# A change to a kernel

A Trainium2 kernel in Tile for eight cores. Each change is traced through the code before it is run; then its result is given, and at the end why.

## The inputs

From the reference program:

~~~python
D_MODEL = 1024
BATCH = 1
SEQ = 512
DEPTH = 1
N_HEADS = 8
HEAD_DIM = 128
GDN_WIDTH = N_HEADS * HEAD_DIM
SC_WIDTH = D_MODEL
CONV_W = 3
CHUNK = 64
D_FF = 4 * D_MODEL
LN_EPS = 1e-5
RMS_EPS = 1e-6
L2_EPS = 1e-6
DEEPNORM_ALPHA = (2 * DEPTH) ** 0.25
DEEPNORM_BETA = (8 * DEPTH) ** -0.25
IN_SPLITS = (3 * GDN_WIDTH,
             GDN_WIDTH,
             2 * N_HEADS,
             2 * N_HEADS,
             SC_WIDTH,
             SC_WIDTH,
             SC_WIDTH,
             D_MODEL,
             D_MODEL)
IN_COLS = sum(IN_SPLITS)
kernel_name = 'hybrid_gdn_shortconv_deepnorm_encoder'
_drawn_inputs = setup_float32
def setup_float32(seed: int = 0) -> dict:
    key = jax.random.key(0)
    ks = jax.random.split(key, 20)
    f32 = jnp.float32
    nrm = lambda k, shape, s: jax.random.normal(k, shape, f32) * s
    x = jax.random.normal(ks[0], (BATCH, SEQ, D_MODEL), f32)
    w_in = nrm(ks[1], (DEPTH, D_MODEL, IN_COLS), D_MODEL ** -0.5)
    conv_qkv = nrm(ks[2], (DEPTH, CONV_W, 3 * GDN_WIDTH), CONV_W ** -0.5)
    a_log = jnp.log(jax.random.uniform(ks[3], (DEPTH, 2, N_HEADS), f32, 1.0, 16.0))
    dt = jnp.exp(jax.random.uniform(ks[4], (DEPTH, 2, N_HEADS), f32,
                                    math_log(1e-3), math_log(1e-1)))
    dt_bias = dt + jnp.log(-jnp.expm1(-dt))
    gdn_norm_w = 1.0 + nrm(ks[5], (DEPTH, HEAD_DIM), 0.02)
    w_o_gdn = nrm(ks[6], (DEPTH, GDN_WIDTH, D_MODEL), GDN_WIDTH ** -0.5)
    conv_sc = nrm(ks[7], (DEPTH, CONV_W, SC_WIDTH), CONV_W ** -0.5)
    w_o_sc = nrm(ks[8], (DEPTH, SC_WIDTH, D_MODEL), SC_WIDTH ** -0.5)
    w_out = nrm(ks[9], (DEPTH, D_MODEL, D_MODEL), DEEPNORM_BETA * D_MODEL ** -0.5)
    ln1_g = 1.0 + nrm(ks[10], (DEPTH, D_MODEL), 0.02)
    ln1_b = nrm(ks[11], (DEPTH, D_MODEL), 0.02)
    w_up = nrm(ks[12], (DEPTH, D_MODEL, D_FF), D_MODEL ** -0.5)
    b_up = nrm(ks[13], (DEPTH, D_FF), 0.02)
    w_down = nrm(ks[14], (DEPTH, D_FF, D_MODEL), DEEPNORM_BETA * D_FF ** -0.5)
    b_down = nrm(ks[15], (DEPTH, D_MODEL), 0.02)
    ln2_g = 1.0 + nrm(ks[16], (DEPTH, D_MODEL), 0.02)
    ln2_b = nrm(ks[17], (DEPTH, D_MODEL), 0.02)
    return {'x': x, 'w_in': w_in, 'conv_qkv': conv_qkv, 'a_log': a_log, 'dt_bias': dt_bias,
            'gdn_norm_w': gdn_norm_w, 'w_o_gdn': w_o_gdn, 'conv_sc': conv_sc, 'w_o_sc': w_o_sc,
            'w_out': w_out, 'ln1_g': ln1_g, 'ln1_b': ln1_b, 'w_up': w_up, 'b_up': b_up,
            'w_down': w_down, 'b_down': b_down, 'ln2_g': ln2_g, 'ln2_b': ln2_b}
def setup_float32(seed=0):
    import zlib
    import numpy as np
    out = dict(_drawn_inputs(seed))
    spreads = {}
    factors = {'gdn_norm_w': 22.599,
     'ln1_g': 2.792,
     'ln1_b': 2.751,
     'b_up': 4.773,
     'b_down': 18.726,
     'ln2_g': 8.122,
     'ln2_b': 8.191}
    for name, (base, spread) in spreads.items():
        noise = np.random.default_rng([zlib.crc32(name.encode()), seed]).standard_normal(out[name].shape)
        drawn = base * np.exp(spread * noise) if base else spread * noise
        out[name] = jnp.asarray(drawn.astype(out[name].dtype))
    for name, factor in factors.items():
        out[name] = (out[name] * factor).astype(out[name].dtype)
    return out
def setup_inputs():
    return {k: jnp.asarray(v).astype(jnp.bfloat16) for k, v in setup_float32(0).items()}
~~~

## The kernel

This version passes the check below.

~~~python
import contextlib
import numpy as np
import ml_dtypes
import concourse.bass as bass
from concourse import mybir
BF = mybir.dt.bfloat16
F32 = mybir.dt.float32
AF = mybir.ActivationFunctionType
OP = mybir.AluOpType
ALPHA = 2.0 ** 0.25
GROUPS = [list(range(8))]
AXES = ("core_a", "core_b", "hbm")
LEVELS = (2, 4, 8, 16, 32, 64)
def input_shard_spec():
    return {
        "w_up": (None, None, AXES),
        "b_up": (None, AXES),
        "w_down": (None, AXES, None),
    }
def _const_table():
    idx = np.arange(128)
    eye = np.eye(128)
    cols = []
    for d in range(2):
        bad = idx[None, :] < idx[:, None] if d == 0 else idx[None, :] > idx[:, None]
        cols.append(np.where(bad, -1e30, 0.0))
    cols.append(1.0 - eye)
    for d in range(2):
        first = (idx % 2) == 0
        near = (idx[:, None] // 2) == (idx[None, :] // 2)
        rows = first if d == 0 else ~first
        cols.append(-1.0 * (near & rows[:, None] & ~rows[None, :]))
    for d in range(2):
        for s in LEVELS:
            low = (idx // s) % 2 == 0
            f = low if d == 0 else ~low
            near = (idx[:, None] // (2 * s)) == (idx[None, :] // (2 * s))
            m = eye - (near & ~f[:, None] & f[None, :])
            cols.append(m[:, f])
    cols.append(((idx[:, None] - idx[None, :]) % 16 == 0) / 1024.0)
    cols.append((idx[:, None] == idx[None, :] // 16) * 1.0)
    return np.concatenate(cols, axis=1).astype(ml_dtypes.bfloat16)
def kernel(tc, ins, outs):
    nc = tc.nc
    V, S, G, PE = nc.vector, nc.scalar, nc.gpsimd, nc.tensor
    tab = nc.inline_tensor(_const_table(), name="tab")
    x = ins["x"][0]
    w_in = ins["w_in"][0]
    out = outs[0][0]
    with contextlib.ExitStack() as st:
        sb = st.enter_context(tc.sbuf_pool(name="sb", bufs=1))
        ps = st.enter_context(tc.psum_pool(name="ps", bufs=1))
        def T(shape, dt=BF, name=None, tag=None, bufs=1):
            if tag is None:
                return sb.tile(shape, dt, name=name)
            return sb.tile(shape, dt, name=name, tag=tag, bufs=bufs)
        cnt = [0]
        def P(tag, dt=F32, bufs=2):
            cnt[0] += 1
            shape = [128, 512] if dt == F32 else [128, 1024]
            return ps.tile(shape, dt, tag=tag, bufs=bufs, name="%s_%d" % (tag, cnt[0]))
        oA = T([128, 8, 64], name="oA")
        scA = T([128, 8, 64], name="scA")
        gA = T([128, 8, 2, 64], name="gA")
        x1A = [T([128, 8, 8, 16], name="x1A%d" % i) for i in range(4)]
        rcv = [T([128, 8, 128], name="rcv%d" % i) for i in range(4)]
        outb = [T([128, 1024], name="outb%d" % i) for i in range(4)]
        dests = [oA, scA, gA, *x1A, *rcv, *outb]
        cc = st.enter_context(
            tc.collective(replica_groups=GROUPS, shared_outs=[t[:] for t in dests], sems=len(dests))
        )
        semof = {id(t): s for t, s in zip(dests, cc.sems)}
        def send(dst, src, dst_ap=None, **kw):
            sem = semof[id(dst)]
            inc = cc.remote_dma_broadcast_einops(dst[:] if dst_ap is None else dst_ap, src, remote_sem=sem, **kw)
            cc.wait_inc(sem, inc, acquire=[dst[:]])
        st.enter_context(tc.manual_schedule())
        wm = T([128, 512], name="wm")
        V.memset(wm[:], 0.0)
        epsln = T([128, 1], F32, name="epsln")
        V.memset(epsln[:], 1e-5)
        warm = T([128, 4], F32, name="warm")
        S.activation(warm[:, 0:1], epsln[:], AF.Softplus)
        vpid = nc.vector.partition_id()
        def spin(p, n, cols=512):
            for _ in range(n):
                PE.matmul(p[:, 0:cols], lhsT=wm[:, 0:128], rhs=wm[:, 0:cols], start=True, stop=True)
        wp = P("pj")
        spin(wp, 6)
        ident = T([128, 128], name="ident")
        G.memset(ident[:], 0.0)
        G.affine_select(out=ident[:], in_=ident[:], compare_op=OP.not_equal, fill=1.0, base=0,
                        pattern=[[-1, 128]], channel_multiplier=1)
        ones32 = T([128, 128], name="ones32")
        G.memset(ones32[:], 1.0)
        tri = []
        for d in range(2):
            t = T([128, 128], name="tri%d" % d)
            sgn = 1 if d == 0 else -1
            G.affine_select(out=t[:], in_=ones32[:], compare_op=OP.is_ge, fill=0.0, base=0,
                            pattern=[[sgn, 128]], channel_multiplier=-sgn)
            tri.append(t)
        rows = T([64, 128], name="rows")
        G.memset(rows[:], 0.0)
        rms1 = T([128, 128], name="rms1")
        G.memset(rms1[:], 1.0 / 128)
        mean1 = T([128, 128], name="mean1")
        G.memset(mean1[:], 1.0 / 1024)
        onec = T([128, 1], name="onec")
        G.memset(onec[:], 1.0)
        epsq = T([128, 1], F32, name="epsq")
        G.memset(epsq[:], 128e-6 * 4e-6)
        ecst = T([128, 2], F32, name="ecst")
        G.memset(ecst[:], float(np.e))
        halfc = T([128, 4], F32, name="halfc")
        G.memset(halfc[:], 0.5)
        xrt = T([128, 4, 1024], name="xrt", tag="xr")
        xr = [xrt[:, i] for i in range(4)]
        for i in range(4):
            nc.sync.dma_start(out=xr[i], in_=x[i * 128:(i + 1) * 128, :])
        wab = T([128, 8, 32], name="wab")
        nc.sync.dma_start(out=wab[:], in_=w_in[:, 4096:4128].rearrange("(k p) c -> p k c", p=128))
        pid = nc.sync.partition_id()
        rowt = T([64, 1024], name="rowt")
        adt = T([128, 2, 16], name="adt")
        S.dma_start(out=adt[:, 0, :], in_=ins["a_log"][0:1].rearrange("o d h -> o (d h)").to_broadcast([128, 16]))
        S.dma_start(out=adt[:, 1, :], in_=ins["dt_bias"][0:1].rearrange("o d h -> o (d h)").to_broadcast([128, 16]))
        S.dma_start(out=rowt[0:9, :], in_=ins["conv_qkv"][0].rearrange("t (g c) -> (t g) c", g=3))
        S.dma_start(out=rowt[32:35, :], in_=ins["conv_sc"][0])
        rowb = T([32, 128], name="rowb")
        def load_w(name, col, width=128, n=1):
            t = T([128, 8, width], name=name, tag="w%d" % width, bufs=7 if width == 128 else 1)
            src = w_in[:, bass.ds(pid * width + col, width)].rearrange("(k p) c -> p k c", p=128)
            for h in range(n):
                ks = slice(h * 8 // n, (h + 1) * 8 // n)
                nc.sync.dma_start(out=t[:, ks, :], in_=src[:, ks, :])
            return t
        wk = load_w("wk", 1024, n=2)
        ctab = T([128, 1664], name="ctab")
        nc.sync.dma_start(out=ctab[:, 0:384], in_=tab[:, 0:384])
        wq = load_w("wq", 0)
        nc.sync.dma_start(out=ctab[:, 384:1664], in_=tab[:, 384:1664])
        wv = load_w("wv", 2048)
        nc.sync.dma_start(out=rowb[0:8, :], in_=ins["ln1_g"][0].rearrange("(k c) -> k c", k=8))
        nc.sync.dma_start(out=rowb[8:16, :], in_=ins["ln1_b"][0].rearrange("(k c) -> k c", k=8))
        nc.sync.dma_start(out=rowb[16:20, :], in_=ins["b_up"][0].rearrange("(f c) -> f c", f=4))
        nc.sync.dma_start(out=rowb[20:21, :], in_=ins["gdn_norm_w"][0:1, :])
        wz = load_w("wz", 3072)
        wg = load_w("wg", 4128 + 3072, 256)
        wscc = load_w("wscc", 4128 + 1024)
        wscx = load_w("wscx", 4128 + 2048)
        wscb = load_w("wscb", 4128)
        rq = T([8, 2, 128], name="rq")
        nc.sync.dma_start(out=rq[:, 0, :], in_=ins["ln1_b"][0].rearrange("(q c) -> q c", q=8))
        nc.sync.dma_start(out=rq[:, 1, :], in_=ins["b_down"][0].rearrange("(q c) -> q c", q=8))
        def load_big(name, src, n, tag=None):
            t = T([128, 8, 1024], name=name, tag=tag)
            v = src.rearrange("(k p) c -> p k c", p=128)
            step = 8 // n
            for i in range(n):
                nc.sync.dma_start(out=t[:, i * step:(i + 1) * step, :], in_=v[:, i * step:(i + 1) * step, :])
            return t
        wosc = load_big("wosc", ins["w_o_sc"][0], 2, tag="wb")
        wog = load_big("wog", ins["w_o_gdn"][0], 2)
        wout = load_big("wout", ins["w_out"][0], 2)
        wup = T([128, 8, 512], name="wup")
        nc.sync.dma_start(out=wup[:], in_=ins["w_up"][0].rearrange("(k p) c -> p k c", p=128))
        wdn = T([128, 4, 1024], name="wdn", tag="xr")
        nc.sync.dma_start(out=wdn[:], in_=ins["w_down"][0].rearrange("(k p) c -> p k c", p=128))
        ln2 = T([128, 2, 128], name="ln2")
        for j, nm in enumerate(("ln2_g", "ln2_b")):
            nc.sync.dma_start(out=ln2[:, j, :], in_=ins[nm][0].rearrange("(q c) -> q c", q=8).unsqueeze(1).to_broadcast([8, 16, 128]))
        big = [ctab[:, d * 128:(d + 1) * 128] for d in range(2)]
        nident = ctab[:, 256:384]
        m1 = [ctab[:, 384 + d * 128:384 + (d + 1) * 128] for d in range(2)]
        lvm = [[ctab[:, 640 + (d * 6 + l) * 64:640 + (d * 6 + l + 1) * 64] for l in range(6)] for d in range(2)]
        def bc(ap, n):
            return ap.unsqueeze(1).to_broadcast([128, n, ap.shape[-1]])
        def bl(ap, n):
            return ap.unsqueeze(2).to_broadcast([128, ap.shape[-1], n])
        def c4(ap):
            return ap.rearrange("p (c t) -> p c t", c=4)
        def mm(o, l, r, a=True, z=True, **kw):
            PE.matmul(o, lhsT=l, rhs=r, start=a, stop=z, **kw)
        def ck(c):
            return slice(c * 128, (c + 1) * 128)
        xT = T([128, 8, 512], name="xT")
        for i in range(4):
            for h, (tag, eng) in enumerate((("z", V.tensor_copy), ("u", S.copy))):
                p = P(tag, BF)
                for k in range(4):
                    PE.transpose(p[:, ck(k)], xr[i][:, ck(h * 4 + k)], ident[:])
                eng(xT[:, h * 4:h * 4 + 4, ck(i)], p[:, 0:512].rearrange("p (k t) -> p k t", k=4))
        pab = P("g")
        for c in range(4):
            for k in range(8):
                mm(pab[:, c * 32:(c + 1) * 32], xT[:, k, ck(c)], wab[:, k, :], k == 0, k == 7)
        adsel = T([128, 2], F32, name="adsel")
        V.tensor_copy(adsel[:].unsqueeze(2), adt[:, 1, :].rearrange("p (d h) -> p d h", d=2)[:, :, bass.ds(vpid, 1)])
        alsel = T([128, 2], F32, name="alsel")
        V.tensor_copy(alsel[:].unsqueeze(2), adt[:, 0, :].rearrange("p (d h) -> p d h", d=2)[:, :, bass.ds(vpid, 1)])
        aexp = T([128, 2], F32, name="aexp")
        G.tensor_tensor(aexp[:], ecst[:], alsel[:], op=OP.pow)
        V.tensor_copy(rows[0:9, :].unsqueeze(1), rowt[0:9, :].rearrange("p (h c) -> p h c", h=8)[:, bass.ds(vpid, 1), :])
        V.tensor_copy(rows[32:35, :].unsqueeze(1), rowt[32:35, :].rearrange("p (h c) -> p h c", h=8)[:, bass.ds(vpid, 1), :])
        abv = pab[:, 0:128].rearrange("p (c y h) -> p y c h", c=4, y=4)
        absel = T([128, 4, 4], F32, name="absel")
        V.tensor_copy(absel[:].unsqueeze(3), abv[:, :, :, bass.ds(vpid, 1)])
        sm = T([128, 4, 8], F32, name="sm")
        av, sp, g8, binv = (sm[:, i, :] for i in range(4))
        V.tensor_tensor(av.rearrange("p (d c) -> p d c", d=2), absel[:, 0:2, :], bl(adsel[:], 4), op=OP.add)
        eb = T([128, 8], F32, name="eb")
        V.tensor_scalar(eb[:].rearrange("p (d c) -> p d c", d=2), absel[:, 2:4, :], -1.0, 80.0, op0=OP.mult, op1=OP.min)
        S.activation(sp, av, AF.Softplus)
        S.activation(eb[:], eb[:], AF.Exp)
        ghi = T([128, 8], name="ghi")
        glo = T([128, 8], name="glo")
        V.scalar_tensor_tensor(g8.rearrange("p (d c) -> p d c", d=2), sp.rearrange("p (d c) -> p d c", d=2), -1.0,
                               bl(aexp[:], 4), op0=OP.mult, op1=OP.mult)
        V.tensor_copy(ghi[:], g8)
        V.tensor_tensor(glo[:], g8, ghi[:], op=OP.subtract)
        prow = P("g", BF)
        PE.transpose(prow[:, 0:64], rows[:], ident[0:64, 0:64])
        cw = T([128, 64], F32, name="cw")
        V.tensor_copy(cw[:], prow[:, 0:64])
        def taps(cols, name, eng=G):
            t = T([128, 3, 128], name=name)
            for j, c in enumerate(cols):
                eng.tensor_scalar(t[:, j, :], ident[:], cw[:, c:c + 1], None, op0=OP.mult)
            return t
        tk = taps((1, 4, 7), "tk", V)
        tq = taps((0, 3, 6), "tq")
        def proj(p, w, ks, off=0):
            for k in ks:
                mm(p[:], w[:, k, off:off + 128], xT[:, k, :], k == 0, k == 7)
        def conv(y, t, src):
            mm(y[:], t[:, 1, :], src[:], True, False)
            mm(y[:, 1:512], t[:, 0, :], src[:, 0:511], False, False)
            mm(y[:, 0:511], t[:, 2, :], src[:, 1:512], False, True)
        def silu2(y, r):
            th = T([128, 512], F32, name=r.name + "t", tag="ct", bufs=2)
            S.activation(th[:], y[:], AF.Tanh, scale=0.5)
            V.scalar_tensor_tensor(r[:], th[:], 1.0, y[:], op0=OP.add, op1=OP.mult)
        env = {}
        kT, qT, vT = (T([128, 512], name=n) for n in ("kT", "qT", "vT"))
        jobs, pending = [], []
        def flush():
            while pending:
                pending.pop(0)()
        def bg(n=1):
            for _ in range(n):
                if not jobs:
                    return
                dep, fn = jobs.pop(0)
                if dep:
                    flush()
                e = fn()
                if e:
                    pending.append(e)
        def add(fn, dep=False):
            jobs.append((dep, fn))
        def add_proj(w, evac, off=0):
            box = {}
            def step(j):
                if j == 0:
                    box["p"] = P("pj")
                proj(box["p"], w, (2 * j, 2 * j + 1), off)
                return (lambda: evac(box["p"])) if j == 3 else None
            return [lambda j=j: step(j) for j in range(4)]
        def raw(name):
            def evac(p):
                env[name] = T([128, 512], name=name, tag="cs", bufs=2)
                S.copy(env[name][:], p[:])
            return evac
        def j_conv(tf, name, r):
            def run():
                y = P("g")
                conv(y, tf(), env[name])
                return lambda: silu2(y, r)
            return run
        def j_tok(srcT, name, scale=None):
            def run():
                p = P("g", BF)
                for c in range(4):
                    PE.transpose(p[:, ck(c)], srcT[:, ck(c)], ident[:])
                def evac():
                    t = env[name] = T([128, 4, 128], name=name)
                    if scale is None:
                        S.copy(t[:], c4(p[:, 0:512]))
                    else:
                        V.tensor_tensor(t[:], c4(p[:, 0:512]), bl(scale(), 128), op=OP.mult)
                return evac
            return run
        def j_keys():
            run = j_tok(kT, "ktok")()
            def evac():
                run()
                srt = env["srt"] = T([128, 4], F32, name="srt")
                G.tensor_tensor(srt[:], ssp[:], halfc[:], op=OP.pow)
                G.tensor_tensor(srt[:], srt[:], halfc[:], op=OP.mult)
                for nm, row in (("ke", 0), ("kd", 1)):
                    env[nm] = []
                    for d in range(2):
                        t = T([128, 4, 128], name="%s%d" % (nm, d))
                        lo = (1 if nm == "ke" else 0) if d == 0 else (0 if nm == "ke" else 1)
                        G.tensor_tensor(t[:, lo:lo + 3], env["ktok"][:, lo:lo + 3], bl(egx[:, row, d * 4 + lo:d * 4 + lo + 3], 128), op=OP.mult)
                        env[nm].append(t)
                dg, dgl = env["dg"], env["dgl"] = [], []
                for d in range(2):
                    t = T([128, 2, 128], name="dgl%d" % d)
                    for i in range(2):
                        G.tensor_scalar(t[:, i, :], ident[:], egx[:, 2, d * 4 + 1 + i:d * 4 + 2 + i], None, op0=OP.mult)
                    dgl.append(t)
                for d in range(2):
                    t = T([128, 4, 128], name="dg%d" % d)
                    lo = 1 - d
                    G.tensor_tensor(t[:, lo:lo + 3], bc(ident[:], 3), bl(egx[:, 0, d * 4 + lo:d * 4 + lo + 3], 128), op=OP.mult)
                    dg.append(t)
            return evac
        def j_att():
            pa = P("g")
            for c in range(4):
                mm(pa[:, ck(c)], kT[:, ck(c)], qT[:, ck(c)])
            def evac():
                env["AT"] = []
                att = T([128, 4, 128], name="att")
                S.copy(att[:], c4(pa[:]))
                for d in range(2):
                    t = T([128, 4, 128], name="AT%d" % d)
                    G.tensor_tensor(t[:], att[:], dti[d][:], op=OP.mult)
                    env["AT"].append(t)
                q2 = env["q2"] = T([128, 512], name="q2")
                S.activation(q2[:], qT[:], AF.Square, scale=0.128)
            return evac
        def e_z(pz):
            zt = T([128, 512], F32, name="zt", tag="ct", bufs=2)
            S.activation(zt[:], pz[:], AF.Tanh, scale=0.5)
            zz = T([128, 512], F32, name="zz", tag="ct", bufs=2)
            S.activation(zz[:], pz[:], AF.Copy, scale=env["nwh"][:])
            zg = env["zg"] = T([128, 512], name="zg")
            G.tensor_scalar(zt[:], zt[:], 1.0, None, op0=OP.add)
            G.tensor_tensor(zg[:], zt[:], zz[:], op=OP.mult)
        def e_scc(p):
            env["scc"] = T([128, 512], name="scc")
            S.copy(env["scc"][:], p[:])
        def e_scx(p):
            env["prod"] = T([128, 512], name="prod")
            V.tensor_tensor(env["prod"][:], p[:], env["scc"][:], op=OP.mult)
            sc_conv()
        def sc_conv():
            prod = env["prod"]
            scy, yl, yr = (T([128, 512], F32, name=n) for n in ("scy", "scyl", "scyr"))
            G.tensor_scalar(scy[:], prod[:], cw[:, 33:34], None, op0=OP.mult)
            G.tensor_scalar(yl[:, 1:512], prod[:, 0:511], cw[:, 32:33], None, op0=OP.mult)
            G.tensor_scalar(yr[:, 0:511], prod[:, 1:512], cw[:, 34:35], None, op0=OP.mult)
            G.tensor_tensor(scy[:, 1:512], scy[:, 1:512], yl[:, 1:512], op=OP.add)
            G.tensor_tensor(scy[:, 0:511], scy[:, 0:511], yr[:, 0:511], op=OP.add)
            env["scy"] = scy
        def e_scb(p):
            scT = T([128, 512], name="scT")
            V.tensor_tensor(scT[:], p[:], env["scy"][:], op=OP.mult)
            send(scA, scT[:], rearrange="R p (g S a) -> S p R (g a)", sizes={"g": 4, "a": 16})
        def e_gate(b):
            def evac(p):
                if b == 0:
                    env["gs"], env["gt"] = T([128, 2, 512], name="gs"), T([128, 2, 512], name="gt")
                gs, gt = env["gs"], env["gt"]
                S.activation(gt[:, b, :], p[:], AF.Tanh, scale=0.5)
                V.tensor_scalar(gs[:, b, :], gt[:, b, :], 0.5, 0.5, op0=OP.mult, op1=OP.add)
                if b:
                    send(gA, gs[:].rearrange("p b t -> p (b t)"), dst_ap=gA[:].rearrange("p r b t -> p r (b t)"),
                         rearrange="R p (g S a) -> S p R (g a)", sizes={"g": 8, "a": 16})
            return evac
        def f_small():
            prow = P("g", BF)
            PE.transpose(prow[:, 0:21], rowb[0:21, :], ident[0:21, 0:21])
            cb = T([128, 21], F32, name="cb")
            V.tensor_copy(cb[:], prow[:, 0:21])
            nwh = T([128, 1], F32, name="nwh")
            V.tensor_scalar(nwh[:], cb[:, 20:21], 0.5, None, op0=OP.mult)
            b1c = T([128, 8], name="b1c")
            V.tensor_copy(b1c[:], cb[:, 8:16])
            xmy = T([128, 8, 64], name="xmy")
            V.tensor_copy(xmy[:].rearrange("p k (g a) -> p (k g) a", g=4).unsqueeze(2),
                          xT[:].rearrange("p k (g s a) -> p (k g) s a", g=4, a=16)[:, :, bass.ds(vpid, 1), :])
            env.update(cb=cb, nwh=nwh, b1c=b1c, xmy=xmy)
            yield
        def j_small():
            for _ in f_small():
                pass
        Q, VV, Z = add_proj(wq, raw("qs")), add_proj(wv, raw("vs_")), add_proj(wz, e_z)
        CC, CX, CB = add_proj(wscc, e_scc), add_proj(wscx, e_scx), add_proj(wscb, e_scb)
        G0, G1 = add_proj(wg, e_gate(0)), add_proj(wg, e_gate(1), 128)
        D = True
        vtok = j_tok(vT, "vs", lambda: env["srt"][:])
        for fn in (*Q, *VV, j_conv(lambda: tq, "qs", qT), j_keys, j_small, Z[0], Z[1], Z[2], Z[3], j_conv(lambda: tv, "vs_", vT), G0[0],
                   j_att, G0[1], G0[2], G0[3], j_tok(qT, "qtok"), vtok, G1[0], G1[1], G1[2], G1[3], *CC, *CX, *CB):
            add(fn)
        kp = P("pj")
        proj(kp, wk, range(8))
        ks = T([128, 512], name="ks", tag="cs", bufs=2)
        S.copy(ks[:], kp[:])
        zf = [[T([128, 4, 128], name="zf%d_%d" % (d, l), tag="zf%d" % (d * 6 + l)) for l in range(6)] for d in range(2)]
        def zinit(ls, eng):
            for l in ls:
                for d in range(2):
                    eng.tensor_copy(zf[d][l][:], bc(ident[:], 4))
        zinit((0, 1), V)
        pgc = P("u")
        for d in range(2):
            mm(pgc[:, d * 4:d * 4 + 4], tri[d][:], ghi[:, d * 4:d * 4 + 4], True, False)
            mm(pgc[:, d * 4:d * 4 + 4], tri[d][:], glo[:, d * 4:d * 4 + 4], False, True)
        mm(pgc[:, 8:16], ones32[:], ghi[:], True, False)
        mm(pgc[:, 8:16], ones32[:], glo[:], False, True)
        gex = T([128, 3, 8], F32, name="gex")
        ngc = T([128, 8], F32, name="ngc")
        V.tensor_scalar(ngc[:], pgc[:, 0:8], -1.0, None, op0=OP.mult)
        V.tensor_copy(gex[:, 0, :], pgc[:, 0:8])
        V.tensor_copy(gex[:, 2, :], pgc[:, 8:16])
        V.tensor_tensor(gex[:, 1, :], gex[:, 2, :], gex[:, 0, :], op=OP.subtract)
        V.tensor_scalar(binv, eb[:], 1.0, None, op0=OP.add)
        egx = T([128, 3, 8], F32, name="egx")
        S.activation(egx[:], gex[:], AF.Exp)
        dti = []
        tv = taps((2, 5, 8), "tv", V)
        zinit((2, 3), V)
        def decay_mm(d):
            p = P("z")
            for c in range(4):
                n = d * 4 + c
                mm(p[:, ck(c)], ghi[:, n:n + 1].to_broadcast([128, 128]), tri[d][:], True, False)
                mm(p[:, ck(c)], glo[:, n:n + 1].to_broadcast([128, 128]), tri[d][:], False, False)
                mm(p[:, ck(c)], ident[:], big[d], False, True)
            return p
        def decay_exp(d, p, cs):
            if not cs[0]:
                dti.append(T([128, 4, 128], name="dti%d" % d))
            for c in cs:
                S.activation(dti[d][:, c, :], p[:, ck(c)], AF.Exp, bias=ngc[:, d * 4 + c:d * 4 + c + 1])
        pd0 = decay_mm(0)
        yk = P("g")
        conv(yk, tk, ks)
        pd1 = decay_mm(1)
        silu2(yk, kT)
        decay_exp(0, pd0, (0, 1, 2, 3))
        ksq = T([128, 512], name="ksq")
        V.tensor_tensor(ksq[:], kT[:], kT[:], op=OP.mult)
        decay_exp(1, pd1, (0, 1, 2, 3))
        bg(2)
        pg = P("g")
        for c in range(4):
            mm(pg[:, ck(c)], kT[:, ck(c)], kT[:, ck(c)])
        pss = P("u")
        for c in range(4):
            mm(pss[:, c:c + 1], ksq[:, ck(c)], onec[:])
        N, U, Tm, nm_ = [], [], [], []
        for d in range(2):
            N.append(T([128, 4, 128], name="N%d" % d, tag="N%d" % d))
            nm_.append(T([128, 4, 128], name="Nm%d" % d, tag="Nm%d" % d))
            Tm.append(T([128, 4, 128], name="Tm%d" % d, tag="Tm%d" % d))
            U.append(T([128, 4, 128], name="U%d" % d))
        ssp = T([128, 4], F32, name="ssp")
        V.tensor_scalar(ssp[:], pss[:, 0:4], 4e-6, None, op0=OP.add)
        ai = T([128, 8], F32, name="ai")
        V.tensor_tensor(ai[:].rearrange("p (d c) -> p d c", d=2), binv.rearrange("p (d c) -> p d c", d=2),
                        bc(ssp[:], 2), op=OP.mult)
        aa = T([128, 8], F32, name="aa")
        V.reciprocal(aa[:], ai[:])
        flush()
        def nmat(d):
            for c in range(4):
                V.scalar_tensor_tensor(N[d][:, c, :], pg[:, ck(c)], aa[:, d * 4 + c:d * 4 + c + 1], dti[d][:, c, :],
                                       op0=OP.mult, op1=OP.mult)
            V.tensor_tensor(nm_[d][:], N[d][:], bc(m1[d], 4), op=OP.mult)
            G.affine_select(out=N[d][:], in_=N[d][:], compare_op=OP.not_equal, fill=1.0, base=0,
                            pattern=[[0, 4], [-1, 128]], channel_multiplier=1)
            p = P("u")
            mm(c4(p[:]), ident[:], bc(ident[:], 4), True, False)
            bg(2 if d == 0 else 0)
            for c in range(4):
                mm(p[:, ck(c)], nm_[d][:, c, :], ident[:], False, c == 3)
            S.copy(Tm[d][:], c4(p[:]))
        nmat(0)
        bg(2)
        nmat(1)
        for d in range(2):
            V.tensor_tensor(U[d][:], nm_[d][:], bc(ident[:], 4), op=OP.add)
        zinit((4, 5), G)
        def half(ap, s, hf):
            return ap.rearrange("p c (q two s) -> p c q two s", two=2, s=s)[:, :, :, hf, :]
        def half1(ap, s, hf):
            return ap.rearrange("p (q two s) -> p q two s", two=2, s=s)[:, :, hf, :]
        FH = [(0, 1), (1, 0)]
        FILL = ((2, 3), (2, 2), (2, 3), (2, 2), (2, 2), (2, 2))
        for l, s in enumerate(LEVELS):
            pz, pu = [], []
            for d in range(2):
                F, H = FH[d]
                p = P("z")
                for c in range(4):
                    mm(p[:, c * 64:(c + 1) * 64], N[d][:, c, :], half1(Tm[d][:, c, :], s, F))
                pz.append(p)
            for d in range(2):
                F, H = FH[d]
                V.tensor_tensor(half(zf[d][l][:], s, F), pz[d][:, 0:256].rearrange("p (c q s) -> p c q s", c=4, s=s),
                                bc(lvm[d][l], 4).rearrange("p c (q s) -> p c q s", s=s), op=OP.mult)
            flush()
            bg(FILL[l][0])
            for d in range(2):
                F, H = FH[d]
                z = zf[d][l]
                p = P("u")
                if s < 64:
                    for c in range(4):
                        mm(p[:, 256 + c * 64:256 + (c + 1) * 64], U[d][:, c, :], half1(z[:, c, :], s, F))
                for c in range(4):
                    mm(p[:, c * 64:(c + 1) * 64], z[:, c, :], half1(U[d][:, c, :], s, H))
                pu.append(p)
            for d in range(2):
                F, H = FH[d]
                if s < 64:
                    (S.copy if d == 0 else V.tensor_copy)(half(Tm[d][:], s, F), pu[d][:, 256:512].rearrange("p (c q s) -> p c q s", c=4, s=s))
            for d in range(2):
                F, H = FH[d]
                S.copy(half(U[d][:], s, H), pu[d][:, 0:256].rearrange("p (c q s) -> p c q s", c=4, s=s))
            bg(FILL[l][1])
        na = T([128, 8], F32, name="na")
        V.tensor_scalar(na[:], aa[:], -1.0, None, op0=OP.mult)
        S.activation(warm[:, 1:2], env["gs"][:, 1, 0:1], AF.Abs_reciprocal_sqrt, bias=epsln[:])
        ke, kd, dg, dgl, AT, qtok, vs, q2 = (env[n] for n in ("ke", "kd", "dg", "dgl", "AT", "qtok", "vs", "q2"))
        un, wn, pw, pn = [], [], [], []
        LO = [1, 0]
        for d in range(2):
            p = P("z")
            for c in range(4):
                mm(p[:, ck(c)], U[d][:, c, :], vs[:, c, :])
            pn.append(p)
            p = P("g")
            for c in range(LO[d], LO[d] + 3):
                mm(p[:, ck(c)], U[d][:, c, :], ke[d][:, c, :])
            pw.append(p)
            un.append(T([128, 4, 128], name="un%d" % d, tag="Tm%d" % d))
            wn.append(T([128, 4, 128], name="wn%d" % d, tag="N%d" % d))
        V.tensor_tensor(un[0][:], c4(pn[0][:]), bl(aa[:, 0:4], 128), op=OP.mult)
        for c in range(3):
            S.activation(wn[1][:, c, :], pw[1][:, ck(c)], AF.Copy, scale=na[:, 4 + c:5 + c])
        V.tensor_tensor(wn[0][:, 1:4], c4(pw[0][:])[:, 1:4], bl(na[:, 1:4], 128), op=OP.mult)
        V.tensor_tensor(un[1][:], c4(pn[1][:]), bl(aa[:, 4:8], 128), op=OP.mult)
        bg(2)
        order = [[0, 1, 2, 3], [3, 2, 1, 0]]
        SS = [{}, {}]
        MT = []
        def state(d, i):
            c = order[d][i]
            p = P("z")
            mm(p[:, 0:128], kd[d][:, c, :], un[d][:, c, :], True, i == 0)
            if i:
                mm(p[:, 0:128], MT[d][:, c - 1, :], SS[d][c][:], False, True)
            s_ = T([128, 128], name="S%d_%d" % (d, i))
            (S.copy if d == 0 else V.tensor_copy)(s_[:], p[:, 0:128])
            SS[d][order[d][i + 1]] = s_
        def trans(d):
            p = P("u")
            for c in (1, 2):
                mm(p[:, ck(c)], ident[:], dgl[d][:, c - 1, :], True, False)
                mm(p[:, ck(c)], wn[d][:, c, :], kd[d][:, c, :], False, True)
            m = T([128, 2, 128], name="MT%d" % d)
            (V.tensor_copy if d == 0 else S.copy)(m[:], c4(p[:])[:, 1:3])
            MT.append(m)
        PT = []
        def reads(d):
            p = P("g")
            lo = LO[d]
            for c in range(lo, lo + 3):
                mm(p[:, ck(c)], qtok[:, c, :], dg[d][:, c, :], True, False)
                mm(p[:, ck(c)], wn[d][:, c, :], AT[d][:, c, :], False, True)
            t = T([128, 512], name="PT%d" % d)
            S.copy(t[:, lo * 128:lo * 128 + 384], p[:, lo * 128:lo * 128 + 384])
            PT.append(t)
        state(0, 0)
        trans(0)
        bg(1)
        state(1, 0)
        trans(1)
        flush()
        reads(0)
        state(0, 1)
        reads(1)
        state(1, 1)
        po = [P("u"), P("u")]
        for h in range(2):
            mm(po[h][:, 0:256], wm[:, 0:128], wm[:, 0:256])
        for c in range(4):
            for d in range(2):
                mm(po[c // 2][:, ck(c % 2)], un[d][:, c, :], AT[d][:, c, :], False, False, skip_group_check=True)
        state(0, 2)
        state(1, 2)
        bg(2)
        for c, d in ((1, 0), (2, 1), (1, 1), (2, 0), (0, 1), (3, 0)):
            mm(po[c // 2][:, ck(c % 2)], SS[d][c][:], PT[d][:, ck(c)], False, False, skip_group_check=True)
        zg = env["zg"]
        cb, b1c, xmy = env["cb"], env["b1c"], env["xmy"]
        o2 = T([128, 512], name="o2", tag="zf0")
        rs = T([128, 512], name="rs", tag="zf1")
        og = T([128, 512], name="og", tag="zf2")
        oT = T([128, 512], name="oT", tag="zf3")
        hs = [slice(0, 256), slice(256, 512)]
        prs = [P("z"), P("z")]
        for h in range(2):
            mm(prs[h][:, 0:256], rms1[:], q2[:, hs[h]], True, False)
        for h in range(2):
            S.activation(o2[:, hs[h]], po[h][:, 0:256], AF.Square)
            V.tensor_tensor(og[:, hs[1 - h]], po[1 - h][:, 0:256], zg[:, hs[1 - h]], op=OP.mult)
        for h in range(2):
            mm(prs[h][:, 0:256], rms1[:], o2[:, hs[h]], False, True)
            S.activation(rs[:, hs[h]], prs[h][:, 0:256], AF.Abs_reciprocal_sqrt, bias=epsq[:])
            V.tensor_tensor(oT[:, hs[h]], og[:, hs[h]], rs[:, hs[h]], op=OP.mult)
        send(oA, oT[:], rearrange="R p (g S a) -> S p R (g a)", sizes={"g": 4, "a": 16})
        while jobs:
            bg(1)
        flush()
        xpad = T([128, 4, 8, 2, 16], name="xpad", tag="w128", bufs=7)
        G.memset(xpad[:], 0.0)
        rowq = T([8, 128], F32, name="rowq")
        V.scalar_tensor_tensor(rowq[:], rq[:, 0, :], ALPHA, rq[:, 1, :], op0=OP.mult, op1=OP.add)
        sel8 = T([8, 128], F32, name="sel8")
        V.tensor_copy(sel8[:], ctab[0:8, 1536:1664])
        avg8 = T([128, 128], F32, name="avg8")
        V.tensor_copy(avg8[:], ctab[:, 1408:1536])
        dga = T([128, 8, 128], name="dga", tag="w128", bufs=7)
        for k in range(8):
            G.tensor_scalar(dga[:, k, :], ident[:], cb[:, k:k + 1], ALPHA, op0=OP.mult, op1=OP.mult)
        gAv = gA[:].rearrange("p r b f -> p (r b f)")
        def yhalf(w, act, h, tag):
            p = P(tag)
            for f in range(4):
                ff = h * 4 + f
                for k in range(8):
                    PE.matmul(p[:, f * 64:(f + 1) * 64], lhsT=w[:, k, ff * 128:(ff + 1) * 128], rhs=act[:, k, :], start=k == 0, stop=k == 7)
            return p
        ybg = T([128, 512], name="ybg")
        pbu = P("u")
        for f in range(4):
            for k in range(8):
                PE.matmul(pbu[:, f:f + 1], lhsT=wup[:, k, f * 128:(f + 1) * 128], rhs=b1c[:, k:k + 1], start=k == 0, stop=k == 7)
        bup = T([128, 4], F32, name="bup")
        V.tensor_tensor(bup[:], pbu[:, 0:4], cb[:, 16:20], op=OP.add)
        for k in range(8):
            if k % 2:
                V.tensor_scalar(wup[:, k, :], wup[:, k, :], cb[:, k:k + 1], None, op0=OP.mult)
            else:
                S.activation(wup[:, k, :], wup[:, k, :], AF.Copy, scale=cb[:, k:k + 1])
        for h in range(2):
            p = yhalf(wosc, scA, h, "z")
            V.tensor_tensor(ybg[:, h * 256:(h + 1) * 256], p[:, 0:256], gAv[:, 512 + h * 256:512 + (h + 1) * 256], op=OP.mult)
        mix = T([128, 512], name="mix", tag="zf4")
        mixf = T([128, 512], name="mixf", tag="zf5")
        for h in range(2):
            sl = slice(h * 256, (h + 1) * 256)
            p = yhalf(wog, oA, h, "pj")
            V.tensor_tensor(mixf[:, sl], p[:, 0:256], gAv[:, sl], op=OP.mult)
            V.tensor_tensor(mix[:, sl], mixf[:, sl], ybg[:, sl], op=OP.add)
        px1 = [P("g"), P("g")]
        for h in range(2):
            PE.matmul(px1[h][:, 0:256], lhsT=wm[:, 0:128], rhs=xmy[:, 0:4, :].rearrange("p k t -> p (k t)"), start=True, stop=True)
        for kh in range(2):
            for ff in range(8):
                for k in range(kh * 4, kh * 4 + 4):
                    PE.matmul(px1[ff // 4][:, (ff % 4) * 64:(ff % 4 + 1) * 64], lhsT=wout[:, k, ff * 128:(ff + 1) * 128],
                              rhs=mix[:, k * 64:(k + 1) * 64], start=False, stop=k == 7 and ff % 4 == 3, skip_group_check=True)
        x1b = T([128, 8, 64], name="x1b", tag="zf9")
        x1q = T([128, 8, 64], name="x1q", tag="zf10")
        for h in range(2):
            sl = slice(h * 4, (h + 1) * 4)
            V.scalar_tensor_tensor(x1b[:, sl, :], xmy[:, sl, :], ALPHA, px1[h][:, 0:256].rearrange("p (f t) -> p f t", f=4),
                                   op0=OP.mult, op1=OP.add)
            S.activation(x1q[:, sl, :], x1b[:, sl, :], AF.Square)
        pst = P("u")
        for k in range(8):
            PE.matmul(pst[:, 0:64], lhsT=mean1[:], rhs=x1b[:, k, :], start=k == 0, stop=k == 7)
        pst2 = P("u")
        for k in range(8):
            PE.matmul(pst2[:, 0:64], lhsT=mean1[:], rhs=x1q[:, k, :], start=k == 0, stop=k == 7)
        musq = T([128, 64], F32, name="musq")
        S.activation(musq[:], pst[:, 0:64], AF.Square)
        var = T([128, 64], F32, name="var")
        V.tensor_tensor(var[:], pst2[:, 0:64], musq[:], op=OP.subtract)
        rstd = T([128, 64], F32, name="rstd")
        S.activation(rstd[:], var[:], AF.Abs_reciprocal_sqrt, bias=epsln[:])
        x1c = T([128, 4, 8, 16], name="x1c", tag="zf7")
        x1n = T([128, 4, 8, 16], name="x1n", tag="zf8")
        for h in range(2):
            V.tensor_tensor(x1c[:, 2 * h:2 * h + 2], x1b[:, :, h * 32:(h + 1) * 32].rearrange("p k (g a) -> p g k a", g=2),
                            pst[:, h * 32:(h + 1) * 32].rearrange("p (g a) -> p g a", g=2).unsqueeze(2).to_broadcast([128, 2, 8, 16]),
                            op=OP.subtract)
        for g in range(4):
            V.tensor_tensor(x1n[:, g], x1c[:, g], bc(rstd[:, g * 16:(g + 1) * 16], 8), op=OP.mult)
            send(x1A[g], x1n[:, g].rearrange("p k t -> p (k t)"), dst_ap=x1A[g][:].rearrange("p r k t -> p r (k t)"),
                 repeat="R p f -> S p R f")
        xs = []
        for g in range(4):
            p = P("z" if g < 2 else "u")
            mm(p[:, 0:128], sel8[:], rowq[:], True, False)
            for j in range(2):
                dst = xpad[:, g].rearrange("p (m j) s a -> p j m s a", j=2)[:, j, :, j, :]
                src = x1n[:, g].rearrange("p (m j) a -> p j m a", j=2)[:, j]
                if j:
                    G.tensor_copy(dst, src)
                else:
                    S.copy(dst, src)
            for m in range(4):
                for j in range(2):
                    mm(p[m * 32:(m + 1) * 32, 0:128], xpad[:, g, 2 * m + j].rearrange("p s a -> p (s a)"),
                       dga[:, 2 * m + j, :], False, False, tile_position=(0, m * 32), skip_group_check=True)
            xs.append(p)
        hTs, pts, sts = {}, {}, {}
        def up(g):
            hTs[g] = hT = T([128, 4, 128], name="hT%d" % g, tag="w128", bufs=7)
            hr = T([128, 4, 128], name="hr%d" % g, tag="w128", bufs=7)
            for e in range(2):
                p = P("pj")
                for f in (2 * e, 2 * e + 1):
                    for k in range(8):
                        mm(p[:, (f % 2) * 128:(f % 2 + 1) * 128].rearrange("p (r t) -> p r t", r=8),
                           wup[:, k, f * 128:(f + 1) * 128], x1A[g][:, :, k, :], k == 0, k == 7)
                for f in (2 * e, 2 * e + 1):
                    S.activation(hr[:, f, :], p[:, (f % 2) * 128:(f % 2 + 1) * 128], AF.Relu, bias=bup[:, f:f + 1])
                V.tensor_tensor(hT[:, 2 * e:2 * e + 2, :], hr[:, 2 * e:2 * e + 2, :], hr[:, 2 * e:2 * e + 2, :], op=OP.mult)
        def down(g, c):
            if c == 0:
                pts[g] = T([128, 1024], name="part%d" % g, tag="xrp", bufs=2)
            p = P("g")
            for f in range(4):
                mm(p[:], hTs[g][:, f, :], wdn[:, f, c * 512:(c + 1) * 512], f == 0, f == 3)
            (S.copy if c == 0 else V.tensor_copy)(pts[g][:, c * 512:(c + 1) * 512], p[:])
            if c:
                send(rcv[g], pts[g][:], rearrange="R (S a) (q c) -> S (q a) R c", sizes={"a": 16, "q": 8})
        def last_a(g):
            px = xs[g][:, 0:128]
            for r in range(8):
                mm(px, ident[:], rcv[g][:, r, :], False, r == 7)
            s1 = T([128, 2], F32, name="s1_%d" % g)
            V.tensor_reduce(s1[:, 0:1], px, axis=mybir.AxisListType.X, op=OP.add)
            s2 = T([128, 1], F32, name="s2_%d" % g)
            sq = T([128, 128], F32, name="sq%d" % g, tag="sq", bufs=2)
            S.activation(sq[:], px, AF.Square, accum_out=s2[:])
            sts[g] = [s1, s2]
        def last_b(g):
            s1, s2 = sts[g]
            pm = xs[g][:, 256:258]
            mm(pm[:, 0:1], avg8[:], s1[:, 0:1])
            mm(pm[:, 1:2], avg8[:], s2[:])
            m_ = T([128, 2], F32, name="mean_%d" % g)
            V.tensor_copy(m_[:], pm)
            v_ = T([128, 1], F32, name="var_%d" % g)
            V.scalar_tensor_tensor(v_[:], m_[:, 0:1], m_[:, 0:1], m_[:, 1:2], op0=OP.mult, op1=OP.subtract)
            r_ = T([128, 1], F32, name="rstd_%d" % g)
            S.activation(r_[:], v_[:], AF.Abs_reciprocal_sqrt, scale=-1.0, bias=epsln[:])
            sts[g] += [m_, r_]
        def last_c(g):
            _, _, m_, r_ = sts[g]
            x2c = T([128, 128], F32, name="x2c_%d" % g, tag="x2c", bufs=2)
            V.scalar_tensor_tensor(x2c[:], xs[g][:, 0:128], m_[:, 0:1], ln2[:, 0, :], op0=OP.subtract, op1=OP.mult)
            fin = T([128, 128], name="fin%d" % g)
            V.scalar_tensor_tensor(fin[:], x2c[:], r_[:], ln2[:, 1, :], op0=OP.mult, op1=OP.add)
            send(outb[g], fin[:], repeat="R (q a) c -> S (R a) (q c)", sizes={"q": 8, "a": 16})
            nc.sync.dma_start(out=out[g * 128:(g + 1) * 128, :], in_=outb[g][:])
        up(0)
        up(1)
        down(0, 0)
        down(0, 1)
        up(2)
        down(1, 0)
        down(1, 1)
        up(3)
        last_a(0)
        down(2, 0)
        last_b(0)
        down(2, 1)
        last_c(0)
        last_a(1)
        down(3, 0)
        last_b(1)
        down(3, 1)
        last_c(1)
        last_a(2)
        last_b(2)
        last_c(2)
        last_a(3)
        last_b(3)
        last_c(3)
~~~

## The check

Each version is built for the chip and then run in the instruction-level simulator with its race detector on. The run must end, and the outputs must be finite and agree with the reference within bounds. A version can fail by a data race, a semaphore race, a deadlock, NaN or inf, wrong values, a read of memory that it has not written, or a refusal by the build. The simulator fills memory that was never written with NaN and refuses most reads of bytes that still belong to an earlier tile. Tile gives a tile its slot at its first write; tiles of one tag take their slots in the order in which the code first writes them, while other ready work may be reordered; a deadlock over slots is found when the kernel is built.

## Change 1, to the kernel above

~~~diff
--- before.py
+++ after.py
@@ -238,7 +238,7 @@
             mm(y[:, 1:512], t[:, 0, :], src[:, 0:511], False, False)
             mm(y[:, 0:511], t[:, 2, :], src[:, 1:512], False, True)
         def silu2(y, r):
-            th = T([128, 512], F32, name=r.name + "t", tag="ct", bufs=2)
+            th = T([128, 512], F32, name=r.name + "t", tag="ct", bufs=4)
             S.activation(th[:], y[:], AF.Tanh, scale=0.5)
             V.scalar_tensor_tensor(r[:], th[:], 1.0, y[:], op0=OP.add, op1=OP.mult)
         env = {}
@@ -333,29 +333,25 @@
                 S.activation(q2[:], qT[:], AF.Square, scale=0.128)
             return evac
         def e_z(pz):
-            zt = T([128, 512], F32, name="zt", tag="ct", bufs=2)
+            zt = T([128, 512], F32, name="zt", tag="ct", bufs=4)
             S.activation(zt[:], pz[:], AF.Tanh, scale=0.5)
-            zz = T([128, 512], F32, name="zz", tag="ct", bufs=2)
+            zz = T([128, 512], F32, name="zz", tag="ct", bufs=4)
             S.activation(zz[:], pz[:], AF.Copy, scale=env["nwh"][:])
             zg = env["zg"] = T([128, 512], name="zg")
-            G.tensor_scalar(zt[:], zt[:], 1.0, None, op0=OP.add)
-            G.tensor_tensor(zg[:], zt[:], zz[:], op=OP.mult)
+            V.scalar_tensor_tensor(zg[:], zt[:], 1.0, zz[:], op0=OP.add, op1=OP.mult)
         def e_scc(p):
             env["scc"] = T([128, 512], name="scc")
             S.copy(env["scc"][:], p[:])
         def e_scx(p):
             env["prod"] = T([128, 512], name="prod")
             V.tensor_tensor(env["prod"][:], p[:], env["scc"][:], op=OP.mult)
-            sc_conv()
-        def sc_conv():
-            prod = env["prod"]
-            scy, yl, yr = (T([128, 512], F32, name=n) for n in ("scy", "scyl", "scyr"))
-            G.tensor_scalar(scy[:], prod[:], cw[:, 33:34], None, op0=OP.mult)
-            G.tensor_scalar(yl[:, 1:512], prod[:, 0:511], cw[:, 32:33], None, op0=OP.mult)
-            G.tensor_scalar(yr[:, 0:511], prod[:, 1:512], cw[:, 34:35], None, op0=OP.mult)
-            G.tensor_tensor(scy[:, 1:512], scy[:, 1:512], yl[:, 1:512], op=OP.add)
-            G.tensor_tensor(scy[:, 0:511], scy[:, 0:511], yr[:, 0:511], op=OP.add)
-            env["scy"] = scy
+        def j_csc():
+            y = P("g")
+            conv(y, env["tsc"], env["prod"])
+            def evac():
+                env["scy"] = T([128, 512], F32, name="scy", tag="ct", bufs=4)
+                S.copy(env["scy"][:], y[:])
+            return evac
         def e_scb(p):
             scT = T([128, 512], name="scT")
             V.tensor_tensor(scT[:], p[:], env["scy"][:], op=OP.mult)
@@ -393,8 +389,8 @@
         G0, G1 = add_proj(wg, e_gate(0)), add_proj(wg, e_gate(1), 128)
         D = True
         vtok = j_tok(vT, "vs", lambda: env["srt"][:])
-        for fn in (*Q, *VV, j_conv(lambda: tq, "qs", qT), j_keys, j_small, Z[0], Z[1], Z[2], Z[3], j_conv(lambda: tv, "vs_", vT), G0[0],
-                   j_att, G0[1], G0[2], G0[3], j_tok(qT, "qtok"), vtok, G1[0], G1[1], G1[2], G1[3], *CC, *CX, *CB):
+        for fn in (*Q, *VV, j_conv(lambda: tq, "qs", qT), j_keys, Z[0], Z[1], Z[2], Z[3], j_small, j_conv(lambda: tv, "vs_", vT), G0[0],
+                   j_att, G0[1], G0[2], G0[3], j_tok(qT, "qtok"), *G1, vtok, *CC, *CX, CB[0], CB[1], j_csc, CB[2], CB[3]):
             add(fn)
         kp = P("pj")
         proj(kp, wk, range(8))
@@ -466,6 +462,7 @@
                         bc(ssp[:], 2), op=OP.mult)
         aa = T([128, 8], F32, name="aa")
         V.reciprocal(aa[:], ai[:])
+        bg(2)
         flush()
         def nmat(d):
             for c in range(4):
@@ -491,7 +488,7 @@
         def half1(ap, s, hf):
             return ap.rearrange("p (q two s) -> p q two s", two=2, s=s)[:, :, hf, :]
         FH = [(0, 1), (1, 0)]
-        FILL = ((2, 3), (2, 2), (2, 3), (2, 2), (2, 2), (2, 2))
+        FILL = ((2, 2), (2, 3), (2, 3), (2, 2), (2, 2), (2, 2))
         for l, s in enumerate(LEVELS):
             pz, pu = [], []
             for d in range(2):
@@ -505,6 +502,8 @@
                 V.tensor_tensor(half(zf[d][l][:], s, F), pz[d][:, 0:256].rearrange("p (c q s) -> p c q s", c=4, s=s),
                                 bc(lvm[d][l], 4).rearrange("p c (q s) -> p c q s", s=s), op=OP.mult)
             flush()
+            if l == 4:
+                S.activation(warm[:, 1:2], env["gt"][:, 1, 0:1], AF.Abs_reciprocal_sqrt, bias=epsln[:])
             bg(FILL[l][0])
             for d in range(2):
                 F, H = FH[d]
@@ -524,9 +523,12 @@
                 F, H = FH[d]
                 S.copy(half(U[d][:], s, H), pu[d][:, 0:256].rearrange("p (c q s) -> p c q s", c=4, s=s))
             bg(FILL[l][1])
+            if l == 5:
+                flush()
+            if l == 2:
+                env["tsc"] = taps((32, 33, 34), "tsc")
         na = T([128, 8], F32, name="na")
         V.tensor_scalar(na[:], aa[:], -1.0, None, op0=OP.mult)
-        S.activation(warm[:, 1:2], env["gs"][:, 1, 0:1], AF.Abs_reciprocal_sqrt, bias=epsln[:])
         ke, kd, dg, dgl, AT, qtok, vs, q2 = (env[n] for n in ("ke", "kd", "dg", "dgl", "AT", "qtok", "vs", "q2"))
         un, wn, pw, pn = [], [], [], []
         LO = [1, 0]
~~~

### Trace

1. The diff, hunk by hunk.
- `silu2`: tag `ct` goes from 2 to 4 buffers.
- `e_z`: `zt`, `zz` get `bufs=4`; two `G` ops become one `V.scalar_tensor_tensor` into `zg`.
- `sc_conv` and its tiles `scy`, `scyl`, `scyr` are removed; `j_csc` convolves on PE into `P("g")`, and its evacuation writes `scy` under tag `ct`.
- Job list: `j_small` moves behind `Z[3]`, `vtok` behind `G1`, and `j_csc` sits between `CB[1]` and `CB[2]`.
- An added `bg(2)` stands before the `flush()` after `aa`.
- `FILL` levels 0 and 1 become (2,2), (2,3).
- At `l == 4` the `warm` activation now reads `gt`; the old one after the loop is removed.
- At `l == 5` a `flush()` is added; after `l == 2`, `taps((32, 33, 34), "tsc")`.

2. Job numbering, needed for every later question. Q is 1-4, VV 5-8, conv qs 9, `j_keys` 10, Z 11-14, `j_small` 15, conv vs_ 16, G0[0] 17, `j_att` 18, G0[1..3] 19-21, qtok 22, G1 23-26, vtok 27, CC 28-31, CX 32-35, CB[0..1] 36-37, `j_csc` 38, CB[2..3] 39-40. The trips run as follows.
- `bg(2)` runs 1-2; the new `bg(2)` runs 3-4; `flush` evacuates qs.
- `nmat(0)` runs 5-6; the next `bg(2)` runs 7-8.
- Level 0: flush vs_, then 9-10, then 11-12.
- Level 1: flush conv qs and keys, then 13-14, then 15-17.
- Level 2: flush `e_z` and conv vs, then 18-19, then 20-22.
- Level 3: flush att, gate 0, qtok; then 23-26.
- Level 4: flush gate 1, then 27-28, 29-30.
- Level 5: flush vs, then 31-32, 33-34; the added flush runs `e_scc`.
- After the loop: 35-36; `bg(1)` 37; flush `e_scx`; `bg(2)` 38-39; the final loop runs 40, then flush.

3. Does `e_z` read `env["nwh"]` before `j_small` sets it? `Z[3]` is job 14, and its evacuation only enters `pending`. All jobs have `dep=False`, so `bg` never flushes. The next flush is at level 2, while job 15 ran inside level 1's `bg(3)`, and `j_small` runs `f_small` to its end and updates `env` at once. `nwh` is written by `V.tensor_scalar` before the `S.activation` that scales with it. Closed by the count in step 2.

4. Is each other name present at its first use? `env["qs"]` is set before job 9, and `env["vs_"]` at level 0 for job 16. `srt` is set by the keys evacuation at level 1, and the `vs` evacuation needs it at level 5. `vT` is written at level 2, before vtok at level 4. `gt` is created by gate 0 at level 3, and column 1 is written by gate 1 in the level 4 flush, directly ahead of the new `warm` line. `tsc` is made after level 2, used in job 38. `prod` is written in the flush before `reads(0)`, ahead of job 38. After the loop, `ke, kd, dg, dgl, AT, qtok, vs, q2` were all evacuated by the level 5 flush. `scc` is written by the added flush, before `e_scx`.

5. Does `scy` exist when `e_scb` reads it? At the final flush `pending` holds the `j_csc` evacuation (38) first and `e_scb` (40) second, popped in order. `S.copy(env["scy"][:], y[:])` precedes the multiply; Tile supplies the wait between ACT and DVE.

6. PSUM tag `g`, two buffers: can a third tile be first written before the first is read in program order? The order is conv qs, keys (both flushed at level 1), `prow` (read inside job 15), conv vs (flushed at level 2), att and qtok (flushed at level 3), vtok (flushed at level 5), `pw[0]`, `pw[1]`, reads 0, reads 1, `j_csc`. At most two are unread at any point. `j_csc` takes the slot of reads 0, whose `S.copy` into `PT0` is already emitted. Its own reader lies in the final flush, before `px1` takes that slot. No cycle arises.

7. PSUM tag `pj`, two buffers. Q takes `wp`'s slot and VV `kp`'s; Z takes Q's, evacuated before `nmat`. G0 at job 17 takes VV's, read at level 0. G1 (23) takes Z's, read at level 2. CC (28) takes G0's, read at level 3. CX (32) takes G1's, read at level 4. CB (36) takes CC's, whose read is exactly the added `l == 5` flush. Each reuse follows a read already in program order, except Q's of the slot of `wp`, which nothing reads.

8. Tag `ct`, four buffers: `kTt`, `qTt`, `zt`, `zz`, then `vTt` in slot 0 and `scy` in slot 1. `kTt` and `qTt` are consumed by their `scalar_tensor_tensor` long before. All four sites state `bufs=4`, and every tile is 2 KiB per partition. Space: two more slots add 4096 bytes and `tsc` adds 768, while three removed F32 tiles free 6144. The total shrinks. Tag `cs`: `vs_` reuses `ks`, last read by the `yk` convolution.

9. Values of the new convolution. `taps` puts column 32 at index 0, 33 at 1, 34 at 2. `conv` uses index 1 unshifted with `start=True` over all 512 columns, index 0 from `src[:, 0:511]` into 1:512, and index 2 from 1:512 into 0:511. The removed code has the same alignment: 33 centre, 32 left, 34 right. The first matmul sets the bits over the whole bank; the Trainium skill on PSUM says that later ones without `first_mm` then add. The taps become bf16, as the q, k and v taps already are; the inputs are bf16, so this rounds nothing. While the CB group is open in `pj`, this start clears only its own bank.

10. Legality. The fused `e_z` op computes (zt + 1)·zz, the old product, with both SBUF inputs starting at partition 0. The Trainium skill on VectorE ties its hang to inputs in different quadrants, so none arises. `tsc` on GpSimd reads only `ident` and `cw`, both SBUF. `e_scb` has one PSUM input.

11. Does the new `warm` activation yield inf? Its input is a tanh, possibly negative, plus 1e-5; the function takes the absolute value, and an exact cancellation would need a bf16 tanh of -1e-5 as the F32 constant holds it, which bf16 cannot represent to that precision. Column 1 of `warm` is read nowhere. Later ACT work uses copies, squares and this function; Tanh and Exp lie earlier.

12. Sends. `gA` leaves at level 4; `scA` still leaves after `oA` in the final flush. Each destination keeps its own semaphore and increments unchanged. The removed GpSimd block carried no explicit waits.

13. Weighing: nothing found fails. The riskiest new access is `env["nwh"]` in `e_z`, closed by level 1's `bg(3)` running `j_small` ahead of the level 2 `flush()`; next is `j_csc` reading `prod`, closed by the flush before `reads(0)`. The forecast is that the version passes.

Verdict before the run: it passes the check (chance of passing: 93 in 100).

### Result

The version passed the check.

## Why change 1 passed

A near version deadlocked:

~~~text
concourse.bass_interp.DeadlockException: Deadlock detected!
Tile pj_63_882 (needed by I-883, InstMatmult from kernel.py::184) is waiting for a slot of tag 'pj' of pool 'ps' (bufs=2); all of that tag's slots are held by pj_51_783, pj_56_830.
If the tiles on a line above must be live at the same time, raise bufs= for their tag or give some of them another tag.
Core 0, ins I-884, InstMatmult from kernel.py::184 deadlocked waiting for instruction I-883, InstMatmult from kernel.py::184 to start in instruction I-884
Core 0, ins I-886, InstMatmult from kernel.py::184 deadlocked waiting for instruction I-884, InstMatmult from kernel.py::184 to start in instruction I-886
[cut]
~~~

From that version to this one:

~~~diff
--- before.py
+++ after.py
@@ -391,5 +391,5 @@
         vtok = j_tok(vT, "vs", lambda: env["srt"][:])
         for fn in (*Q, *VV, j_conv(lambda: tq, "qs", qT), j_keys, Z[0], Z[1], Z[2], Z[3], j_small, j_conv(lambda: tv, "vs_", vT), G0[0],
-                   j_att, G0[1], G0[2], G0[3], j_tok(qT, "qtok"), vtok, G1[0], G1[1], G1[2], G1[3], *CC, *CX, CB[0], CB[1], j_csc, CB[2], CB[3]):
+                   j_att, G0[1], G0[2], G0[3], j_tok(qT, "qtok"), *G1, vtok, *CC, *CX, CB[0], CB[1], j_csc, CB[2], CB[3]):
             add(fn)
         kp = P("pj")
@@ -503,4 +503,6 @@
                                 bc(lvm[d][l], 4).rearrange("p c (q s) -> p c q s", s=s), op=OP.mult)
             flush()
+            if l == 4:
+                S.activation(warm[:, 1:2], env["gt"][:, 1, 0:1], AF.Abs_reciprocal_sqrt, bias=epsln[:])
             bg(FILL[l][0])
             for d in range(2):
@@ -522,9 +524,10 @@
                 S.copy(half(U[d][:], s, H), pu[d][:, 0:256].rearrange("p (c q s) -> p c q s", c=4, s=s))
             bg(FILL[l][1])
+            if l == 5:
+                flush()
             if l == 2:
                 env["tsc"] = taps((32, 33, 34), "tsc")
         na = T([128, 8], F32, name="na")
         V.tensor_scalar(na[:], aa[:], -1.0, None, op0=OP.mult)
-        S.activation(warm[:, 1:2], env["gs"][:, 1, 0:1], AF.Abs_reciprocal_sqrt, bias=epsln[:])
         ke, kd, dg, dgl, AT, qtok, vs, q2 = (env[n] for n in ("ke", "kd", "dg", "dgl", "AT", "qtok", "vs", "q2"))
         un, wn, pw, pn = [], [], [], []
~~~

The tightest place is tag `pj`, which has two PSUM slots. The added `bg(2)` after `V.reciprocal(aa[:], ai[:])` pulls jobs forward. `CC[3]` (job 31) queues `e_scc` in level 5, `CX[0]` (32) takes the other slot there, and `CB[0]` (36) needs CC's slot in the `bg(2)` just after `un` is formed.

In the passing version `if l == 5: flush()` emits `S.copy(env["scc"][:], p[:])` before that, so the slot is freed by an instruction already ahead.

The near version lacks that flush. Counting `P()` calls, CC is `pj_51`, CX is `pj_56` after four more tiles, and CB is `pj_63` after six more; these are the names in the message. There `e_scc` is emitted only by the `flush()` before `reads(0)`. On ACT it stands behind the `state(0, 0)` copy, whose matmuls stand behind `CB[0]` on PE. The message shows the PE half; the ACT half is cut and follows from the code.

The rule comes from the code and the message: under `tc.manual_schedule()`, a tile that reuses a slot must not be issued ahead of its previous holder's reader when that reader depends, directly or not, on instructions that stand behind the new tile's first write, and all of that tag's other slots stay held. Before the change, `CB[0]` ran after that `flush()`.

On a chip. No chip run of this version is shown, and a pass in the simulator leaves that open.

The trace in hindsight. Step 7 decided it: it walked the `pj` slots tile by tile and named "the added `l == 5` flush" as the read that frees CC's slot for `CB[0]`. The job numbering of step 2 recounts correctly, 34 jobs by the end of the loop and `CB[0]` as job 36. The bytes in step 8 also hold: 4096 and 768 added against 6144 freed.

One sentence of step 11 is incomplete: later ACT work also includes `AF.Relu` in `up`, which leaves the step's conclusion unchanged. 

Step 13 called `env["nwh"]` the riskiest access; the near version's deadlock puts the narrowest margin in `pj`. The pass agrees with steps 9 and 11 in the simulator: the bf16 taps stay within bounds, and the early `warm` activation raised no failure.

To carry over. When a change adds background-job slots to a hand-ordered schedule, renumber the jobs and check that each tile reusing a two-slot PSUM tag is issued after the flush that emits the previous holder's last read.
